# A change to a kernel

A Trainium2 kernel in raw Bass. Each change is traced through the code before it is run; then its result is given, and at the end why.

## The inputs

From the reference program:

~~~python
D_MODEL = 2048
BATCH = 1
SEQ = 256
DEPTH = 1
POOL_WIDTH = D_MODEL // 2
POOL_WINDOWS = (2, 4, 8, 16)
N_POOL_GROUPS = len(POOL_WINDOWS)
POOL_GROUP = POOL_WIDTH // N_POOL_GROUPS
N_Q_HEADS = 16
N_KV_HEADS = 4
GROUP = N_Q_HEADS // N_KV_HEADS
HEAD_DIM = D_MODEL // N_Q_HEADS
NSA_WIDTH = N_Q_HEADS * HEAD_DIM
KV_WIDTH = N_KV_HEADS * HEAD_DIM
CMP_BLOCK = 32
CMP_STRIDE = 16
CMP_HIDDEN = 2 * HEAD_DIM
SEL_BLOCK = 64
N_SEL = 16
WINDOW = 512
Q_BLOCK = 128
ROPE_THETA = 10000.0
EPS = 1e-6
NEG = -1e30
FORCE = 1e6
N_BRANCHES = 2
IN_SPLITS = (POOL_WIDTH, POOL_WIDTH, NSA_WIDTH, KV_WIDTH, KV_WIDTH, KV_WIDTH, KV_WIDTH,
             KV_WIDTH, KV_WIDTH, NSA_WIDTH, 3 * N_Q_HEADS)
D_IN = sum(IN_SPLITS)
FOX_HEADS = 8
FOX_HEAD_DIM = 128
FOX_WIDTH = FOX_HEADS * FOX_HEAD_DIM
ATTN_BLOCK = 128
MLSTM_HEADS = 4
MLSTM_QK_DIM = 128
MLSTM_V_DIM = 256
MLSTM_QK_WIDTH = MLSTM_HEADS * MLSTM_QK_DIM
MLSTM_V_WIDTH = MLSTM_HEADS * MLSTM_V_DIM
MLSTM_CONV = 4
def setup_inputs(seed=0):
    out = dict(first_inputs(seed))
    for name, value in second_inputs(seed + 1).items():
        if name != "x":
            out[name + "_2"] = value
    return out
def setup_inputs(seed=0):
    import zlib
    import numpy as np
    out = dict(_drawn_inputs(seed))
    spreads = {}
    factors = {'cmp_pe_k': 8.0,
     'cmp_pe_v': 3.001,
     'b_merge': 22.689,
     'mlstm_conv_b_2': 6.068,
     'mlstm_i_bias_2': 64.0,
     'fox_out_norm_w_2': 9.419,
     'mlstm_out_norm_w_2': 9.397,
     'norm2_w_2': 9.888,
     'final_norm_w_2': 7.703}
    for name, (base, spread) in spreads.items():
        noise = np.random.default_rng([zlib.crc32(name.encode()), seed]).standard_normal(out[name].shape)
        drawn = base * np.exp(spread * noise) if base else spread * noise
        out[name] = __import__('jax').numpy.asarray(drawn.astype(out[name].dtype))
    for name, factor in factors.items():
        out[name] = (out[name] * factor).astype(out[name].dtype)
    return out
~~~

## The kernel

This version passes the check below. Parts that the changes do not touch are left out, as marked.

~~~python
from contextlib import ExitStack
import numpy as np
import concourse.bass as bass
from concourse import mybir
ALU = mybir.AluOpType
ACT = mybir.ActivationFunctionType
AX = mybir.AxisListType
F32 = mybir.dt.float32
F32R = mybir.dt.float32r
U32 = mybir.dt.uint32
P = 128
T = 256
# ... lines 13 to 29 left out
MH, MV = 4, 256
# ... lines 31 to 44 left out
PAIRS = int(2 * sum(n for _, n in PHASES))
# ... lines 46 to 52 left out
NARROW = {"narrow1": 48, "narrow2": ROW_AT[2] + MH}
# ... lines 54 to 56 left out
PARAMS = [("ident", 128), ("mask", 256), ("cos", 256), ("sin", 256), ("ccos", NC4), ("csin", NC4),
# ... lines 58 to 97 left out
def build_two_blocks(nc, x, stream, cmpw, params, stage1, mixw_in, fnw1, fnw, gates_dram, out):
# ... lines 99 to 103 left out
    with ExitStack() as ctx:
# ... lines 105 to 108 left out
        bank = [ctx.enter_context(nc.psum_tensor(f"bank{b}", [P, 512], F32)) for b in range(8)]
# ... lines 110 to 123 left out
        def prm_rows(name, n):
            o, _ = PO[name]
# ... lines 126 to 128 left out
        ident = prm("ident")
# ... lines 130 to 174 left out
        knat = region(21504, 512).rearrange("p (h d) -> p h d", h=MH)
        av = [region(22016, 264), region(24712, 264)]
        CN = region(22280, 4 * 264).rearrange("p (h e) -> p h e", h=MH)
# ... lines 178 to 218 left out
        hTh_part, hTl_part = sem("hTh_part"), sem("hTl_part")
        mixw_loaded, gates_in, v_read = sem("mixw_loaded"), sem("gates_in"), sem("v_read")
        staged_out = [sem("staged_out0"), sem("staged_out1")]
        bank_free = [sem(f"bank_free{b}") for b in range(4)]
        cw_full = [sem("cw_full0"), sem("cw_full1")]
        cw_used = [sem("cw_used0"), sem("cw_used1")]
        x_in, params_in, stage1_in, fnw_in, out_done = (sem(n) for n in (
            "x_in", "params_in", "stage1_in", "fnw_in", "out_done"))
        sq_done, ms_ready, rt_done, xn_ready, turned, hT_part = (sem(n) for n in (
            "sq_done", "ms_ready", "rt_done", "xn_ready", "turned", "hT_part"))
        (gbr_copied, gbr_turned, gates_ready, pooled, z_ready, y_pool, silu_done, swapped, roped, kb_ready, hid_copied, hid_turned,
         hid_silu, kc_ready, kc_copied, kc_roped, vc_ready, vc_copied) = (sem(n) for n in (
             "gbr_copied", "gbr_turned", "gates_ready", "pooled", "z_ready", "y_pool", "silu_done", "swapped", "roped",
             "kb_ready", "hid_copied", "hid_turned", "hid_silu", "kc_ready", "kc_copied", "kc_roped", "vc_ready", "vc_copied"))
        (scores_ready, scores_read, max_ready, exp_done, probs_ready, probsT_ready, probsT_copied, o_done,
         o_read) = (sem(n) for n in (
             "scores_ready", "scores_read", "max_ready", "exp_done", "probs_ready", "probsT_ready",
             "probsT_copied", "o_done", "o_read"))
        halved = sem("halved")
        merged_ready, x1_ready, x1_normed, x2_ready, fnw1_in = (sem(n) for n in (
            "merged_ready", "x1_ready", "x1_normed", "x2_ready", "fnw1_in"))
        branch_high, branch_split = sem("branch_high"), sem("branch_split")
        y_high, y_split = sem("y_high"), sem("y_split")
        (row_e, row_l, row_y, rows_ready, nat_ready, nat_copied, a_ready,
         conv_done, conv_silu, q_ready, knat_ready, knat_copied, av_ready, C_ready, C_copied) = (sem(n) for n in (
             "row_e", "row_l", "row_y", "rows_ready", "nat_ready",
             "nat_copied", "a_ready", "conv_done", "conv_silu", "q_ready", "knat_ready", "knat_copied",
             "av_ready", "C_ready", "C_copied"))
        (f_scores, f_read, f_max, f_exp, f_T, f_copied, f_o, f_oread) = (sem(n) for n in (
            "f_scores", "f_read", "f_max", "f_exp", "f_T", "f_copied", "f_o", "f_oread"))
        (m_scores, m_max, m_exp, m_sm, m_T, m_copied, m_num, m_read) = (sem(n) for n in (
            "m_scores", "m_max", "m_exp", "m_sm", "m_T", "m_copied", "m_num", "m_read"))
        mo_sig, cells, head_sq, head_ms, head_rt = (sem(n) for n in (
            "mo_sig", "cells", "head_sq", "head_ms", "head_rt"))
        (qs_ready, qs_copied, gate_arg, gate_exp, chosen_ready, chosenT, chosenT_copied) = (
            sem(n) for n in ("qs_ready", "qs_copied", "gate_arg", "gate_exp", "chosen_ready",
                             "chosenT", "chosenT_copied"))
        hot_ready, hot_used = sem("hot_ready"), sem("hot_used")
        g_kept, g_weighted = sem("g_kept"), sem("g_weighted")
        gated = [sem("gated0"), sem("gated1")]
        x3_ready, result = sem("x3_ready"), sem("result")
        dve_step, act_step, pool_step = sem("dve_step"), sem("act_step"), sem("pool_step")
        def stepper(eng, s):
            n = [0]
            def step(ins):
                n[0] += 1
                ins.then_inc(s, 1)
                eng.wait_ge(s, n[0])
            return step
        def loaded(name, i, s):
            return i * 32 + 16 * (G0[name][0] + s // 2 + 1)
        def consumed(name, i, s):
            return i * 2 + (G0[name][0] + s // 2 + 1)
        def rounded(name, i, s):
            return i * 2 + (S0[name] + s // 2 + 1)
        def multiplied(name, i, s):
            return i * 2 + (S0[name] + s // 2 + 2)
        def known_acts(slot):
            i, s = divmod(slot - EARLY, RING)
            return EARLY + 2 * (2 * i + (s == 3))
        def gate_block(j, n):
            return G[:, :, bass.ds(j, n), :]
        def bc(ap, shape):
            return ap.to_broadcast(shape)
        block = ctx.enter_context(nc.Block())
        @block.sync
        def _(sp):
            sp.dma_start(xres[:], x.rearrange("o (b p) d -> p (o b) d", p=P)).then_inc(x_in, 16)
            sp.dma_start(par[:], params).then_inc(params_in, 16)
            for s in range(2):
                sp.dma_start(raw[s][:], stream[s]).then_inc(slot_full[s], 16)
            sp.dma_start(region(stage1_at, n_stage1), stage1).then_inc(stage1_in, 16)
            with sp.Fori(1, PAIRS) as g:
                for s in range(2):
                    sp.wait_ge(raw_free[s], g)
                    sp.dma_start(raw[s][:], stream[g * 2 + s]).then_inc(slot_full[s], 16)
            sp.wait_ge(raw_free[0], PAIRS)
            sp.dma_start(raw[0][:], fnw.partition_broadcast(P)).then_inc(fnw_in, 16)
            sp.wait_ge(result, TB)
            sp.dma_start(out.rearrange("o (b p) d -> p (o b) d", p=P),
                         R[:, 0:TB * D].rearrange("p (b d) -> p b d", b=TB)).then_inc(out_done, 16)
            sp.wait_ge(out_done, 16)
# ... lines 301 to 306 stand in the diff
                    for j in range(4):
                        if b > 0:
                            pe.wait_ge(hT_part, 8 * n + 4 * (b - 1) + j + 1)
                        for c in range(4):
                            last = nc.tensor.transpose(bank[4 + j][:, c * P:(c + 1) * P],
                                                       scr_of[n][:, b * D + (4 * j + c) * P:b * D + (4 * j + c + 1) * P], ident)
                        last.then_inc(turned, 1)
            def t_slot(name, i, s, between=None, order=range(KC), ready=None):
                b, t = s // 2, s % 2
                if t == 0:
                    pe.wait_ge(bank_free[b], i + B0[name][b])
                pe.wait_ge(raw_free[t], consumed(name, i, s))
                for at, k in enumerate(order):
                    if ready is not None:
                        ready(at)
                    ks = slice(k * P, (k + 1) * P)
                    for n, (w, x_) in enumerate(((whi, hTh), (whi, hTl), (wlo, hTh))):
                        last = mm(bank[b][:, t * T:(t + 1) * T], w[t][:, ks], x_[:, k, :],
                                  start=(at == 0 and n == 0), stop=(at == KC - 1 and n == 2))
                    if at == KC - 1:
                        last.then_inc(slot_used[t], 1)
                    if between is not None:
                        between(k)
            def t2_slot(name, i, s):
                t = s % 2
                pe.wait_ge(bank_free[s], i + B0[name][s])
                pe.wait_ge(raw_free[t], consumed(name, i, s))
                for k in range(KC):
                    ks = slice(k * P, (k + 1) * P)
                    both = (bank[s][:], whi[t][:, ks], hT2[:, k, :, :].rearrange("p a t -> p (a t)"))
                    if k == 0:
                        mm(*both, start=True, stop=False)
                    last = mm(bank[s][:, 0:T], wlo[t][:, ks], hTh[:, k, :], start=False, stop=False)
                    if k > 0:
                        last = mm(*both, start=False, stop=(k == KC - 1))
                last.then_inc(slot_used[t], 1)
            def phase_t2(name):
                with pe.Fori(0, G0[name][1]) as i:
                    for s in range(RING):
                        t2_slot(name, i, s)
            def phase_t(name, lo=0, hi=None, between=None):
                with pe.Fori(0, (G0[name][1] if hi is None else hi) - lo) as i:
                    for s in range(RING):
                        t_slot(name, i + lo, s, None if between is None else lambda k: between(i, s, k))
            def pair_slot(name, g, s):
                if s == 0:
                    for b in range(TB):
                        pe.wait_ge(bank_free[b], g + B0[name][b])
                t = s % 2
                pe.wait_ge(raw_free[t], consumed(name, g, s))
                for kk in range(4):
                    k = 4 * s + kk
                    for b in range(TB):
                        ts_ = slice(b * P, (b + 1) * P)
                        for n, (x_, w) in enumerate(((hTh, whi), (hTh, wlo), (hTl, whi))):
                            last = mm(bank[b][:], x_[:, k, ts_], w[t][:, kk * 512:(kk + 1) * 512],
                                      start=(k == 0 and n == 0), stop=(k == KC - 1 and n == 2))
                last.then_inc(slot_used[t], 1)
            def mix_slot(n):
                if n < len(MIX):
                    name, i, s = MIX[n]
                    (t_slot if name == "in2_m" else pair_slot)(name, i, s)
            def phase_n(name, after=None, ready=None):
                with pe.Fori(0, G0[name][1] // 2) as i:
                    for h in range(2):
                        if h == 1 and after is not None:
                            after()
                        for b in range(TB):
                            pe.wait_ge(bank_free[2 * h + b], i + B0[name][2 * h + b])
                        for s in range(RING):
                            t = s % 2
                            pe.wait_ge(raw_free[t], i * 4 + consumed(name, h, s))
                            if ready is not None:
                                ready(s)
                            for kk in range(4):
                                k = 4 * s + kk
                                for b in range(TB):
                                    ts_ = slice(b * P, (b + 1) * P)
                                    for n, (x_, w) in enumerate(((hTh, whi), (hTh, wlo), (hTl, whi))):
                                        last = mm(bank[2 * h + b][:], x_[:, k, ts_], w[t][:, kk * 512:(kk + 1) * 512],
                                                  start=(k == 0 and n == 0), stop=(k == KC - 1 and n == 2))
                            last.then_inc(slot_used[t], 1)
            def narrow(name, dst):
                n = NARROW[name]
                for t in range(2):
                    pe.wait_ge(raw_free[t], consumed(name, 0, t))
                    for kk in range(KC // 2):
                        k, ks = t * KC // 2 + kk, slice(kk * n, (kk + 1) * n)
                        for m, (w, x_) in enumerate(((whi, hTh), (whi, hTl), (wlo, hTh))):
                            last = mm(dst, w[t][:, ks], x_[:, k, :],
                                      start=(k == 0 and m == 0), stop=(k == KC - 1 and m == 2))
                    last.then_inc(slot_used[t], 1)
# ... lines 399 to 405 stand in the diff
                v, s = divmod(n, RING)
                pe.wait_ge(kb_ready, v + 1)
                pe.wait_ge(cw_full[n % 2], 16 * (n // 2 + 1))
                for ll in range(8):
                    l = 8 * s + ll
                    last = mm(bank[6 + v][0:NC4, 0:CH], kb[v][:, l, :], cw[n % 2][:, ll * CH:(ll + 1) * CH],
                              start=(l == 0), stop=(l == CB - 1))
                last.then_inc(cw_used[n % 2], 1)
            def turn_hidden(v):
                pe.wait_ge(hid_copied, v + 1)
                for f in range(2):
                    last = nc.tensor.transpose(bank[4 + v][:, f * NC4:(f + 1) * NC4], hid_rows[v][:, f * P:(f + 1) * P],
                                               ident[0:NC4, 0:NC4])
                last.then_inc(hid_turned, 1)
            def compressed_keys():
                w2k = s1("w2k").rearrange("p (f e) -> p f e", f=2)
                pe.wait_ge(hid_silu, 1)
                for f in range(2):
                    last = mm(bank[4][:, 0:NC4], w2k[:, f, :], hdn[:, 0, f, :], start=(f == 0), stop=(f == 1))
                last.then_inc(kc_ready, 1)
            def compressed_values():
                w2v = s1("w2v").rearrange("p (f e) -> p f e", f=2)
                pe.wait_ge(hid_silu, 2)
                for h in range(HKV):
                    for f in range(2):
                        last = mm(bank[5][0:NCMP, h * DH:(h + 1) * DH], hdn[:, 1, f, h * NCMP:(h + 1) * NCMP],
                                  w2v[:, f, :], start=(f == 0), stop=(f == 1))
                last.then_inc(vc_ready, 1)
            phase_n("in_n", lambda: hidden_slot(0))
            narrow("narrow1", bank[5][0:48, 0:T])
            hidden_slot(1)
            pe.wait_ge(stage1_in, 16)
            for n in range(4 * RING):
                t2_slot("gn", *divmod(n, RING))
                if n == 0:
                    pe.wait_ge(gbr_copied, 1)
                    for b in range(TB):
                        last = nc.tensor.transpose(bank[4][:, b * 48:(b + 1) * 48], gbr_rows[:, b * P:(b + 1) * P],
                                                   ident[0:48, 0:48])
                    last.then_inc(gbr_turned, 1)
                if n in HIDDEN_AT:
                    hidden_slot(2 + HIDDEN_AT.index(n))
                if n == 3:
                    pe.wait_ge(gates_ready, 1)
                    turn_hidden(0)
                if n == 4:
                    compressed_keys()
                if n == 9:
                    turn_hidden(1)
                if n == 10:
                    compressed_values()
            def nsa_scores(u):
                h, qb = divmod(u, TB)
                a, kv, nk = u % 2, h // GQ, (qb + 1) * P
                if u >= 2:
                    pe.wait_ge(scores_read, u - 1)
                    pe.wait_ge(probsT_copied, u - 1)
                q = pT[:, Q0 + h, qb * P:(qb + 1) * P]
                mm(bank[4 + a][:, 0:nk], q, pT[:, KS0 + kv, 0:nk], start=True, stop=True)
                mm(bank[4 + a][:, T:T + nk], q, pT[:, KW0 + kv, 0:nk], start=True, stop=True)
                mm(bank[6 + a][:, 0:NCMP], q, kcT[:, kv * NCMP:(kv + 1) * NCMP], start=True,
                   stop=True).then_inc(scores_ready, 1)
            def nsa_turn(u):
                qb, a = u % TB, u % 2
                nb = qb + 1
                pe.wait_ge(probs_ready, u + 1)
                if u >= 2:
                    pe.wait_ge(probsT_copied, u - 1)
                for br in range(2):
                    for k in range(nb):
                        j = br * nb + k
                        nc.tensor.transpose(bank[6 + a][:, j * P:(j + 1) * P],
                                            SP[:, a, br * T + k * P:br * T + (k + 1) * P], ident)
                nc.tensor.transpose(bank[4 + a][0:NCMP, 0:P], Pc[:, a, 0:NCMP], ident).then_inc(probsT_ready, 1)
            def nsa_values(u):
                h, qb = divmod(u, TB)
                a, kv, nb = u % 2, h // GQ, qb + 1
                pe.wait_ge(probsT_copied, u + 1)
                if qb == 0 and h >= 2:
                    pe.wait_ge(o_read, h - 1)
                o = bank[2 + h % 2][:, qb * P:(qb + 1) * P]
                mm(o, vcs[:, kv * DH:(kv + 1) * DH], PcT[:, a, :], start=True, stop=False)
                for br in range(2):
                    for k in range(nb):
                        j = br * nb + k
                        last = mm(o, vN1[:, br, k, kv * DH:(kv + 1) * DH], PT[:, a, j * P:(j + 1) * P],
                                  start=False, stop=(j == 2 * nb - 1))
                last.then_inc(o_done, 1)
            units = HQ * TB
            pe.wait_ge(roped, 12)
            pe.wait_ge(kc_roped, 1)
            pe.wait_ge(vc_copied, 1)
            nsa_scores(0)
            nsa_scores(1)
            for n in range(BESIDE_FIRST):
                t_slot(*BESIDE[n])
            for b in range(2, 4):
                pe.wait_ge(bank_free[b], B0["in_u"][b])
            for u in range(units):
                nsa_turn(u)
                if u + 2 < units:
                    nsa_scores(u + 2)
                t_slot(*BESIDE[BESIDE_FIRST + u])
                nsa_values(u)
            pe.wait_ge(pooled, 2 * NG)
            pe.wait_ge(probsT_copied, units)
            pe.wait_ge(mixw_loaded, 16)
            mixw = mixw_sb.rearrange("p (g c e) -> p g c e", g=NG, c=2)
            for g in range(NG):
                for e in range(2):
                    for c in range(2):
                        last = mm(bank[4 + g][:, e * T:(e + 1) * T], mixw[:, g, c, e * P:(e + 1) * P],
                                  pT[:, U0 + 2 * g + c, :], start=(c == 0), stop=(c == 1))
                last.then_inc(z_ready, 1)
            phase_t("merge", MERGE_EARLY)
            pe.wait_ge(o_read, HQ)
            for n in range(2 * RING):
                i, s = divmod(n, RING)
                t = s % 2
                pe.wait_ge(bank_free[s], i + B0["pool_out"][s])
                pe.wait_ge(raw_free[t], consumed("pool_out", i, s))
                for e in range(2):
                    for k in range(8):
                        pe.wait_ge(y_split, k // 2 + 1)
                        ks = slice((e * 8 + k) * P, (e * 8 + k + 1) * P)
                        for m, (w, y) in enumerate(((whi, y_hi), (whi, y_lo), (wlo, y_hi))):
                            last = mm(bank[s][:, e * T:(e + 1) * T], w[t][:, ks], y[:, k, :],
                                      start=(k == 0 and m == 0), stop=(k == 7 and m == 2))
                last.then_inc(slot_used[t], 1)
            for s in range(RING):
# ... lines 536 to 542 stand in the diff
            phase_n("in2_v")
            for n in range(2):
                mix_slot(n)
            pe.wait_ge(rows_ready, 1)
            for c in range(TB):
                nc.tensor.transpose(bank[4][:, 8 * c:8 * c + 8], rows[0:8, 6, c * P:(c + 1) * P], ident[0:8, 0:8])
                nc.tensor.transpose(bank[4][:, 16 + 4 * c:20 + 4 * c], rows[0:4, 8, c * P:(c + 1) * P],
                                    ident[0:4, 0:4])
                nc.tensor.transpose(bank[4][:, 24 + 4 * c:28 + 4 * c], rows[0:4, 10, c * P:(c + 1) * P],
                                    ident[0:4, 0:4])
            nc.tensor.transpose(bank[4][:, 32:36], rows[0:4, 11, 0:P], ident[0:4, 0:4]).then_inc(nat_ready, 1)
            def fox_scores(u):
                h, qb = divmod(u, TB)
                a, nk = u % 2, (qb + 1) * P
                if u >= 2:
                    pe.wait_ge(f_read, u - 1)
                mm(bank[4 + a][:, 0:nk], pT[:, FQ0 + h, qb * P:(qb + 1) * P], pT[:, FK0 + h, 0:nk],
                   start=True, stop=False)
                mm(bank[4 + a][:, 0:nk], bc(ident[0:8, h:h + 1], [8, P]), rows[0:8, 7, 0:nk],
                   start=False, stop=True).then_inc(f_scores, 1)
            def fox_turn(u):
                qb, a = u % TB, u % 2
                pe.wait_ge(f_exp, u + 1)
                if u >= 2:
                    pe.wait_ge(f_copied, u - 1)
                for k in range(qb + 1):
                    last = nc.tensor.transpose(bank[6 + a][:, k * P:(k + 1) * P], SP2[:, a, k * P:(k + 1) * P], ident)
                last.then_inc(f_T, 1)
            def fox_values(u):
                h, qb = divmod(u, TB)
                a = u % 2
                pe.wait_ge(f_copied, u + 1)
                if u >= 2:
                    pe.wait_ge(f_oread, u - 1)
                for k in range(qb + 1):
                    last = mm(bank[2 + a][:, 0:DH], PT2[:, a, k * P:(k + 1) * P],
                              vN2[:, h // 4, k, (h % 4) * DH:(h % 4 + 1) * DH], start=(k == 0), stop=(k == qb))
                last.then_inc(f_o, 1)
            units = FH * TB
            pe.wait_ge(nat_copied, 1)
            pe.wait_ge(q_ready, 1)
            for b in range(2, 4):
                pe.wait_ge(bank_free[b], B0["in2_m"][b])
            fox_scores(0)
            fox_scores(1)
            for n in range(2, MIX_FIRST):
                mix_slot(n)
            for u in range(units):
                fox_turn(u)
                if u + 2 < units:
                    fox_scores(u + 2)
                mix_slot(u + MIX_FIRST)
                fox_values(u)
            pe.wait_ge(f_copied, units)
            pe.wait_ge(f_oread, units)
            pe.wait_ge(q_ready, 2)
            for h in range(MH):
                last = nc.tensor.transpose(bank[7][:, h * P:(h + 1) * P], conv[:, 4 + h, 0:P], ident)
            last.then_inc(knat_ready, 1)
            def m_sc(u):
                c, h = divmod(u, MH)
                a = u % 2
                if u >= 2:
                    pe.wait_ge(m_sm, u - 1)
                cs = slice(c * P, (c + 1) * P)
                mm(bank[4 + a][:, 0:P], conv[:, h, cs], conv[:, 4 + h, cs], start=True, stop=True)
                mm(bank[4 + a][:, P:2 * P], bc(ident[0:4, h:h + 1], [4, P]), rows[0:4, 9, cs],
                   start=True, stop=True).then_inc(m_scores, 1)
            def m_turn(u):
                a = u % 2
                pe.wait_ge(m_sm, u + 1)
                if u >= 2:
                    pe.wait_ge(m_copied, u - 1)
                nc.tensor.transpose(bank[6 + a][:, 0:P], Sm[:, a, :], ident).then_inc(m_T, 1)
            def m_values(u):
                c, h = divmod(u, MH)
                a = u % 2
                pe.wait_ge(m_copied, u + 1)
                if u >= 2:
                    pe.wait_ge(m_read, u - 1)
                if c == 1:
                    mm(bank[a][:, 0:MV + 1], conv[:, h, P:2 * P], CN[:, h, 0:MV + 1], start=True, stop=True)
                else:
                    pe.wait_ge(C_copied, h + 1)
                mm(bank[2 + a][:, 0:MV], SmT[:, a, :], vN2[:, 2 + h // 2, c, (h % 2) * MV:(h % 2 + 1) * MV],
                   start=True, stop=True).then_inc(m_num, 1)
            def m_state(h):
                pe.wait_ge(av_ready, h + 1)
                if h >= 2:
                    pe.wait_ge(m_read, h - 1)
                mm(bank[2 + h % 2][:, 0:MV + 1], knat[:, h, :], av[h % 2][:, 0:MV + 1], start=True,
                   stop=True).then_inc(C_ready, 1)
            units = MH * TB
            m_sc(0)
            m_sc(1)
            pe.wait_ge(knat_copied, 1)
            for u in range(units):
                m_turn(u)
                if u + 2 < units:
# ... lines 642 to 656 stand in the diff
                pe.wait_ge(bank_free[b], B0["peer_u0"][b])
            keysT = prm("keysT").rearrange("p (s n) -> p s n", s=2)
            for f in range(TB * 4):
                b, j = divmod(f, 4)
                if f >= 4:
                    pe.wait_ge(qs_copied, f - 3)
                for c in range(4):
                    hp = 4 * j + c
                    last = mm(bank[4 + j][:, c * NK:(c + 1) * NK], qT3[:, hp, b * P:(b + 1) * P],
                              keysT[:, hp % 2, :], start=True, stop=True)
                last.then_inc(qs_ready, 1)
            phase_t("peer_u0", 0, CHOOSE_G - 1)
            for s in range(RING - 1):
                t_slot("peer_u0", CHOOSE_G - 1, s)
            for b in range(TB):
                pe.wait_ge(chosen_ready, b + 1)
                for s in range(3):
                    last = nc.tensor.transpose(bank[4 + b][:, s * P:(s + 1) * P], chosen[:, b, s, :], ident)
                last.then_inc(chosenT, 1)
            t_slot("peer_u0", CHOOSE_G - 1, RING - 1)
            pe.wait_ge(chosenT_copied, 1)
            pe.sem_inc(hot_used, 2)
            def token_gates(i, s, k):
                q, c = k // 8, k % 8 // 2
                if k % 8 == 0:
                    m = i * 8 + (2 * s + q)
                    pe.wait_ge(g_kept, m + 1)
                    pe.wait_ge(g_weighted, m + 1)
                    pe.wait_ge(hot_ready, m + 1)
                if k % 2 == 0:
                    last = mm(bank[4 + (2 * s + q) % 4][:, c * P:(c + 1) * P], second_hot[:, k // 2, :],
                              first_hot[:, k // 2, :], start=True, stop=True)
                    if c == 3:
                        last.then_inc(hot_used, 1)
            phase_t("peer_u0", CHOOSE_G, CHOOSE_G + MAKE_G, token_gates)
            def expert_values(name, i, first, last_group):
                for s in range(RING):
                    t = s % 2
                    pe.wait_ge(raw_free[t], consumed(name, i, s))
                    for b in range(TB):
                        ts_ = slice(b * P, (b + 1) * P)
                        for n, (x_, w) in enumerate(((ghi, whi), (ghi, wlo), (glo, whi))):
                            for c in range(4):
                                last = mm(bank[4 * b + c][:], x_[:, t, ts_], w[t][:, c * 512:(c + 1) * 512],
                                          start=(first and s == 0 and n == 0),
                                          stop=(last_group and s == RING - 1 and n == 2))
                    last.then_inc(slot_used[t], 1)
            for half in range(2):
                if half:
                    pe.wait_ge(v_read, 2)
                    phase_t("peer_u1")
                    pe.wait_ge(v_read, 8)
                else:
                    pe.wait_ge(g_kept, 4 + T // 4)
                    pe.wait_ge(g_weighted, 4 + T // 4)
                for b in range(2):
                    pe.wait_ge(bank_free[b], B0[f"peer_v{half}"][b])
                name = f"peer_v{half}"
                n = G0[name][1]
                expert_values(name, 0, True, False)
                with pe.Fori(1, n - 1) as i:
                    expert_values(name, i, False, False)
                expert_values(name, n - 1, False, True)
        @block.scalar
        def _(act):
            step = stepper(act, act_step)
            A = nc.scalar.activation
            def split(name, i, s):
                t = s % 2
                act.wait_ge(slot_full[t], loaded(name, i, s))
                act.wait_ge(slot_used[t], rounded(name, i, s))
                if name.startswith("peer_v"):
                    A(ghi[:, t, :].rearrange("p (g o t) -> p g o t", o=1, t=4), gate_block(i * 4 + s, 1), ACT.Copy)
                w = 8 * NARROW[name] if name in NARROW else SLOT
                A(whi[t][:, 0:w], raw[t][:, 0:w], ACT.Copy).then_inc(hi_ready[t], 1)
            def phase(name, after, lo=0, hi=None, started=False, ahead=None):
                n = (G0[name][1] if hi is None else hi) - lo
                if not started:
                    split(name, lo, 0)
                if n > 1:
# ... lines 737 to 740 left out
                for s in range(RING):
                    if s + 1 < RING:
                        split(name, lo + n - 1, s + 1)
                    elif ahead is not None:
# ... lines 745 to 876 left out
            def beside_evac(n):
# ... lines 878 to 880 left out
                elif s % 2 == 1:
# ... lines 882 to 996 left out
            A(knat, bank[7][:].rearrange("p (h d) -> p h d", h=MH), ACT.Copy).then_inc(knat_copied, 1)
# ... lines 998 to 1008 left out
            units = MH * TB
# ... lines 1010 to 1126 left out
        def _(pool):
# ... lines 1128 to 1149 left out
        def _(dve):
# ... lines 1151 to 1192 left out
            def phase(name, after, lo=0, hi=None, started=False, ahead=None):
# ... lines 1194 to 1201 left out
                for s in range(RING):
                    if s + 1 < RING:
                        split(name, lo + n - 1, s + 1)
                    elif ahead is not None:
# ... lines 1206 to 1418 left out
            def gate_rows(g, s):
                bl = rows[0:4, 8, P - 1:P]
                if (g, s) == (0, 1):
                    dve.wait_ge(slot_used[1], multiplied("narrow2", 0, 1))
                    V.tensor_scalar(rows[0:8, 0, :], bank[5][0:FH, 0:T], prm_rows("fbias", 8), None, ALU.add)
                    V.tensor_scalar(rows[0:4, 1, :], bank[5][ROW_AT[1]:ROW_AT[1] + MH, 0:T], prm_rows("ibias", 4), None, ALU.add)
                    step(V.tensor_scalar(rows[0:4, 2, :], bank[5][ROW_AT[2]:ROW_AT[2] + MH, 0:T], prm_rows("mfbias", 4), None, ALU.add))
                elif (g, s) == (0, 2):
                    step(V.tensor_scalar(rows[0:8, 4, :], rows[0:8, 0, :], -1.0, None, ALU.mult))
                    step(V.tensor_scalar(rows[0:4, 5, :], rows[0:4, 2, :], -1.0, None, ALU.mult))
                elif (g, s) == (0, 3):
# ... lines 1430 to 1433 left out
                elif (g, s) == (1, 2):
# ... lines 1435 to 1437 left out
                elif (g, s) == (1, 3):
# ... lines 1439 to 1445 left out
                elif (g, s) == (2, 0):
                    V.tensor_scalar(rows[0:8, 7, :], rows[0:8, 6, :], -1.0, None, ALU.mult)
                    step(V.tensor_tensor(rows[0:4, 9, :], rows[0:4, 1, :], rows[0:4, 8, :], ALU.subtract))
                elif (g, s) == (2, 1):
# ... lines 1450 to 1452 left out
                elif (g, s) == (2, 2):
# ... lines 1454 to 1504 left out
            for u in range(units):
# ... lines 1506 to 1511 left out
                if 0 <= u - CONV_UNIT < 8:
# ... lines 1513 to 1515 left out
                    elif u == CONV_UNIT + 4:
# ... lines 1517 to 1523 left out
            def m_mask(u):
                c, h = divmod(u, MH)
# ... lines 1526 to 1542 left out
            def m_out(u):
                c, h = divmod(u, MH)
# ... lines 1545 to 1567 left out
            units = MH * TB
# ... lines 1569 to 1573 left out
            for u in range(units):
# ... lines 1575 to 1579 left out
                if u + 1 < MH:
                    m_scaled(u + 1)
                if u < MH:
# ... lines 1583 to 1594 left out
            for b in range(TB):
                V.tensor_reduce(hss[:, b, 0:8], sq[:, b, 0:1024].rearrange("p (h e) -> p h e", h=FH), AX.X, ALU.add)
                last = V.tensor_reduce(hss[:, b, 8:12], sq[:, b, 1024:2048].rearrange("p (h e) -> p h e", h=MH), AX.X,
# ... lines 1598 to 1603 left out
            for b in range(TB):
                fa = scr2[:, b, 0:1024].rearrange("p (h e) -> p h e", h=FH)
                ce = scr2[:, b, 1024:2048].rearrange("p (h e) -> p h e", h=MH)
                V.tensor_tensor(fa, fa, bc(hrt[:, b, 0:8].unsqueeze(2), [P, FH, DH]), ALU.mult)
                V.tensor_tensor(ce, ce, bc(hrt[:, b, 8:12].unsqueeze(2), [P, MH, MV]), ALU.mult).then_inc(xn_ready, 1)
# ... lines 1609 to 1631 left out
            def choose(b, n):
# ... lines 1633 to 1639 left out
                elif n <= 4:
                    step(top16([(cand[:, b, h, :], finv[:, b, h, :], fini[:, b, h, :])
                                for h in (2 * n - 2, 2 * n - 1)], step))
                elif n == 5:
# ... lines 1644 to 1652 left out
                elif part == 0:
# ... lines 1654 to 1656 left out
                elif part == 1:
# ... lines 1658 to 1779 left out
def layout(i):
# ... lines 1781 to 1820 left out
    table = {
        "ident": np.eye(P), "mask": np.concatenate([np.zeros((P, P)), tri], 1), "cos": cos, "sin": sin,
# ... lines 1823 to 1863 left out
~~~

## The check

Each version is built for the chip and then run in the instruction-level simulator with its race detector on. The run must end, and the outputs must be finite and agree with the reference within bounds. A version can fail by a data race, a semaphore race, a deadlock, NaN or inf, wrong values, a read of memory that it has not written, or a refusal by the build. The simulator fills memory that was never written with NaN and refuses most reads of bytes that still belong to an earlier tile.

## Change 1, to the kernel above

~~~diff
--- before.py
+++ after.py
@@ -301,6 +301,9 @@
         @block.tensor
         def _(pe):
             mm = nc.tensor.matmul
+            def stay_awake(n):
+                for _ in range(n):
+                    mm(bank[7][:, P:2 * P], ident, ident, start=True, stop=True)
             def turn_norm(n):
                 for b in range(TB):
                     pe.wait_ge(xn_ready, TB * n + b + 1)
@@ -399,7 +402,9 @@
             for s_ in (*bank_free, *gated, *slot_used):
                 pe.sem_inc(s_, 1)
             pe.wait_ge(params_in, 16)
+            stay_awake(12)
             turn_norm(0)
+            stay_awake(24)
             pe.wait_ge(hTl_part, 8)
             phase_t2("in_t")
             def hidden_slot(n):
@@ -536,7 +541,9 @@
                 t_slot("nsa_out", 0, s, order=BRANCH_ORDER, ready=lambda n: pe.wait_ge(branch_split, n // 2 + 1))
             phase_t("nsa_out", 1)
             phase_n("out1", ready=lambda s: pe.wait_ge(branch_split, 8 + 2 * (s + 1)))
+            stay_awake(64)
             turn_norm(1)
+            stay_awake(28)
             pe.wait_ge(hTl_part, 16)
             phase_t2("in2_t")
             narrow("narrow2", bank[5][0:NARROW["narrow2"], 0:T])
@@ -642,15 +649,21 @@
                     m_sc(u + 2)
                 if u < MH:
                     m_state(u)
-                elif u == MH:
+                else:
+                    stay_awake(8)
+                if u == MH:
                     pe.wait_ge(bank_free[0], B0["out2"][0])
                     pe.wait_ge(bank_free[1], B0["out2"][1])
                 mix_slot(MIX_FIRST + FH * TB + u)
                 m_values(u)
+            stay_awake(56)
             turn_norm(2)
+            stay_awake(28)
             pe.wait_ge(hTl_part, 24)
             phase_n("out2")
+            stay_awake(24)
             turn_norm(3)
+            stay_awake(28)
             pe.wait_ge(hTl_part, 32)
             phase_t2("wq")
             for b in range(4):
~~~

### Trace

1. The hunks in order.
- Hunk 1 defines `stay_awake(n)`: n matmuls of `ident` by `ident` into `bank[7][:, P:2 * P]`, columns 128 to 255, `start=True, stop=True`, with no wait and no increment.
- Hunk 2 puts `stay_awake(12)` after `pe.wait_ge(params_in, 16)` and `stay_awake(24)` between `turn_norm(0)` and `pe.wait_ge(hTl_part, 8)`.
- Hunk 3 puts 64 before and 28 after `turn_norm(1)`.
- Hunk 4 turns `elif u == MH` into an `else` with `stay_awake(8)` and a separate `if u == MH`, then puts 56 and 28 around `turn_norm(2)`, and 24 and 28 around `turn_norm(3)`.
No semaphore count, shape or SBUF buffer changes.

2. Legality of the new operand. `ident` is the 128 x 128 parameter slice, already the identity operand of the transposes. The output is [128, 128] fp32: 512 bytes inside one 2 KiB bank, written by TensorE. The moving width is 128, under 512. `mm` is `nc.tensor.matmul`, which other calls use with an `ident` slice and `rows`, so the operands are acceptable. Nothing here is refused.

3. Does the first call read `ident` before it is loaded? `sp.dma_start(par[:], params).then_inc(params_in, 16)` fills it, and `pe.wait_ge(params_in, 16)` stands just above `stay_awake(12)`. A full 16 means all the data has landed. Nothing earlier in the tensor block touches bank 7, and no consumer has been signalled yet. The following `turn_norm(0)` rewrites all four 128-column parts of bank 7 on the same engine; the Trainium skill's PSUM page says matmuls start and complete in program order. The 12 are harmless.

4. The call after `turn_norm(0)`. The body is, for b in 0 and 1: `pe.wait_ge(xn_ready, TB * n + b + 1)`, then for j in 0 to 3: for b > 0 `pe.wait_ge(hT_part, 8 * n + 4 * (b - 1) + j + 1)`, then four transposes into `bank[4 + j][:, c * P:(c + 1) * P]`, then `last.then_inc(turned, 1)`.
With n = 0:
- b = 0, j = 0: no hT_part wait, bank 4, turned reaches 1.
- b = 0, j = 3: bank 7 columns 0 to 511, turned reaches 4.
- b = 1, j = 0: wait hT_part >= 1, bank 4, turned reaches 5.
- b = 1, j = 3: wait hT_part >= 4, bank 7 columns 0 to 511, turned reaches 8.
The threshold 4 covers the evacuation of the b = 0 content of bank 7. Nothing in `turn_norm` waits for the evacuation of the b = 1 content, which would be hT_part 8.

5. Suspicion: do the 24 matmuls write bank 7 before the b = 1 content is taken out? The very next PE instructions after the increment of `turned` to 8 are `mm(bank[7][:, P:2 * P], ident, ident, ...)`. The wait that covers the consumer, `pe.wait_ge(hTl_part, 8)`, comes after them. The part overwritten is c = 1 of j = 3, that is chunk k = 13 of tokens 128 to 255. A consumer cannot begin its read before turned reaches 8, which is the completion of the last transpose, and the PE does not pause there. So the copy of bank 7 and the 24 writes of bank 7 have no edge between them in either direction.

6. Could another edge order them? The evacuation code is in omitted lines, but it must read bank 7 for k = 13, since the transposes write only there and later matmuls read `hTh[:, k, :]` for all k. For the PE to be safe it would have to wait, directly or through other waits, on something the reader increments after that read. Between `turned` 8 and the first dummy matmul there is no PE wait at all, so no unseen line on another engine can supply one. The suspicion stays open as an unordered write against a read.

7. What the chip would make of it. The Trainium skill's PSUM page states that a TensorE write and a ScalarE or VectorE read of the same bank and quadrant at one time are a collision, even on disjoint columns. Here the columns overlap too: c = 1 would be replaced by the identity product. Stale or overwritten values would follow, but the unordered access comes first.

8. Hunk 3. The 64 before `turn_norm(1)`: the last earlier user of bank 7 is the `z` product with g = 3. `pool_out` waits on `y_split` up to 4 before using `y_hi`, which presumably follows the reading of all four groups; the consumer lines are omitted. The 28 afterwards repeat step 5 with n = 1: the last wait inside is hT_part >= 8 + 4 = 12, and the wait that covers the reader is hTl_part 16, placed after the matmuls. The same gap.

9. Hunk 4, the control flow. For u = 0 to 3 `m_state(u)` runs; for u = 4 to 7 the `else` runs, and at u = 4 the two `bank_free` waits still run. No wait is lost, so no hang comes from the restructuring.

10. Hunk 4, the bank. At u = 5, a = 1: `m_turn(5)` writes `bank[7][:, 0:P]` and increments m_T to 6; its reader copies into `SmT` and signals `m_copied`. The PE then issues `m_sc(7)`, and `stay_awake(8)` writes bank 7 columns 128 to 255 before `m_values(5)` waits on m_copied >= 6. The columns are disjoint from 0 to 127, but bank and quadrants are the same, so the read of the turned scores can meet the writes. `knat` no longer reads bank 7, because `pe.wait_ge(knat_copied, 1)` precedes the loop. This is a bank conflict rather than an overwrite.

11. The remaining calls. The 56 follow `m_values(7)`, which has waited for m_copied >= 8, so bank 7 is quiet there. The 28 after `turn_norm(2)` precede hTl_part 24 and the 28 after `turn_norm(3)` precede hTl_part 32, each with the gap of step 5. The 24 before `turn_norm(3)` follow `phase_n("out2")`, before which the PE waited for hTl_part 24; the bank's reader is done.

12. Weighing. No hang, no refusal and no unwritten read is found. Four calls write columns 128 to 255 of bank 7 while the last evacuation of that bank is still owed, and the loop call adds a conflict on the bank alone. The earliest is `stay_awake(24)` after `turn_norm(0)`, on every schedule, since no wait separates it from the signalled reader. Wrong values would be the consequence, but the race detector should report the unordered accesses first. The forecast is a data race on bank 7.

Verdict before the run: it fails with a data race (chance of passing: 3 in 100).

### Result

The version failed with a data race.

~~~text
PsumBankConflict: PSUM bank conflict (core 0): DVE READ(bank7) and the earlier PE WRITE(bank7) both use PSUM bank 7, partitions 0-31, and nothing orders them: the earlier instruction is PE instruction #64 and engine DVE is only synchronized with PE instructions through #44.
Prior Instruction I-165 :  PE Matmult out=[dt.float32@bank7_set+128:[[512, 128], [1, 128]]] in=[dt.float32@par_set:[[1672, 128], [1, 128]], dt.float32@par_set:[[1672, 128], [1, 128]]] start_tensor_calc=True stop_tensor_calc=True tile_size=(128, 128) tile_position=(0, 0) 
Current Instruction I-11463 : DVE TensorTensor wait:S[hTl_part]>=6 out=[dt.float32@R_set+24576:[[25088, 128], [1, 512]]] in=[dt.float32@bank7_set:[[512, 128], [1, 512]], dt.float32@par_set+1216:[[1672, 128], [1, 4], [0, 128]]] op=AluOpType.mult  update:S[hT_part]++1
~~~

## Trying a fix

Step 5 found this. DVE, synchronized through PE #44 (12 plus 32 transposes), reads bank 7 as PE #64, the 20th of `stay_awake(24)`, writes it. Steps 8, 10 and 11 name the rest. Dummies need a quiet bank: 0 after each `turn_norm`, the other turn bank in the loop.

~~~diff
--- before.py
+++ after.py
@@ -302,7 +302,7 @@
         def _(pe):
             mm = nc.tensor.matmul
-            def stay_awake(n):
+            def stay_awake(n, b=7):
                 for _ in range(n):
-                    mm(bank[7][:, P:2 * P], ident, ident, start=True, stop=True)
+                    mm(bank[b][:, P:2 * P], ident, ident, start=True, stop=True)
             def turn_norm(n):
                 for b in range(TB):
@@ -405,5 +405,6 @@
             stay_awake(12)
             turn_norm(0)
-            stay_awake(24)
+            pe.wait_ge(bank_free[0], B0["in_t"][0])
+            stay_awake(24, 0)
             pe.wait_ge(hTl_part, 8)
             phase_t2("in_t")
@@ -544,5 +545,6 @@
             stay_awake(64)
             turn_norm(1)
-            stay_awake(28)
+            pe.wait_ge(bank_free[0], B0["in2_t"][0])
+            stay_awake(28, 0)
             pe.wait_ge(hTl_part, 16)
             phase_t2("in2_t")
@@ -651,5 +653,5 @@
                     m_state(u)
                 else:
-                    stay_awake(8)
+                    stay_awake(8, 6 + (u + 1) % 2)
                 if u == MH:
                     pe.wait_ge(bank_free[0], B0["out2"][0])
@@ -659,10 +661,11 @@
             stay_awake(56)
             turn_norm(2)
-            stay_awake(28)
+            stay_awake(28, 0)
             pe.wait_ge(hTl_part, 24)
             phase_n("out2")
             stay_awake(24)
             turn_norm(3)
-            stay_awake(28)
+            pe.wait_ge(bank_free[0], B0["wq"][0])
+            stay_awake(28, 0)
             pe.wait_ge(hTl_part, 32)
             phase_t2("wq")
~~~

Bank 0 is guarded by the same `bank_free` thresholds as the phase that follows, so no count changes. In the loop, `m_values(u - 1)` has waited for `m_copied` to reach u, which leaves the other turn bank quiet. The remaining risks are the bank 0 reads of the last units before `turn_norm(2)`, likely covered by `xn_ready`, and the 64 calls in bank 7, likely covered by `y_split`. A pass is likely. Chance of passing: 87 in 100.

The patched version passed the check.

The run confirms the reading: the patched version passed, not run on a chip. The patch cures the fault and keeps every filler call. The forecast's "Bank 0 is guarded by the same `bank_free` thresholds" is loose at `turn_norm(2)`: no wait was added there, and `m_values` writes bank 0 after the loop's wait. The cover by `xn_ready` and `y_split` rests on left-out lines. No hunk was tested alone.

## Why change 1 failed

The deciding rule is in the message and in the Trainium skill's PSUM page: two engines on one bank and quadrant need an order, whichever columns they touch. In the kernel before the change nothing stood between `turn_norm(0)` and `pe.wait_ge(hTl_part, 8)`, so that wait protected bank 7.

A chip could give wrong results if the two accesses overlap in time (not run): the page says the hardware does not stall and colliding reads return wrong data. Columns 128 to 255 could also hold the identity product before DVE reads them.

The trace in hindsight. The forecast of a data race on bank 7 was right. Steps 5 and 6 decided it, and both hold: the reader was signalled, and no PE wait stood before the first filler matmul. They took the reader from left-out lines; the message settles it as DVE.

Step 8 rested on a guess ("presumably") for `stay_awake(64)`. That call stays on bank 7 in the patched version, which ran clean.

Step 10's conflict, `stay_awake(8)` against the reader of `m_turn(5)`, was not reached in the failing run. The patched version sends those calls to the other turn bank. The repeats after `turn_norm(1)`, `turn_norm(2)` and `turn_norm(3)` were not reached either, and moved to bank 0.

To carry over. When filler matmuls are added to PE, check that the PSUM bank and quadrants they write have no signalled reader still outstanding at that point: if there is one, a PE wait that orders the filler after that read, directly or through other waits, must stand before the filler, even if the columns are disjoint, or the filler must go to a quiet bank or quadrant.
